# A change to a kernel

A Trainium2 kernel in Tile. Each change is traced through the code before it is run; then its result is given, and at the end why.

## The inputs

From the reference program:

~~~python
D_MODEL = 1024
BATCH = 1
SEQ = 256
DEPTH = 2
CHUNK = 64
Q_BLOCK = 128
EPS = 1e-6
GLA_HEADS = 4
GLA_DK = 64
GLA_DV = 128
GLA_RANK = 16
GLA_TAU = 16.0
DSA_HEADS = 4
DSA_HD = 128
IDX_HEADS = 8
IDX_HD = 64
TOPK_MAX = 256
DIFF_HEADS = 4
DIFF_HD = 64
BR_W = 512
N_BRANCH = 3
SIZES = [
    GLA_HEADS * GLA_DK, GLA_HEADS * GLA_DK, GLA_HEADS * GLA_DV, GLA_RANK, BR_W,
    DSA_HEADS * DSA_HD, DSA_HEADS * DSA_HD, DSA_HEADS * DSA_HD,
    IDX_HEADS * IDX_HD, IDX_HD, IDX_HEADS, BR_W,
    DIFF_HEADS * 2 * DIFF_HD, DIFF_HEADS * 2 * DIFF_HD, DIFF_HEADS * 2 * DIFF_HD, BR_W,
    N_BRANCH * D_MODEL,
]
N_IN = int(sum(SIZES))
SPLIT_AT = [int(s) for s in np.cumsum(SIZES)[:-1]]
kernel_name = "hybrid_gla_dsa_diff_chunk_causal"
F32 = jnp.float32
_drawn_inputs = setup_inputs
def setup_inputs(seed: int = 0) -> dict:
    key = jax.random.key(seed)
    ks = jax.random.split(key, 16)
    nrm = jax.random.normal
    L = DEPTH
    return {
        "x": nrm(ks[0], (BATCH, SEQ, D_MODEL), F32),
        "norm_g": 1.0 + 0.02 * nrm(ks[1], (L, D_MODEL), F32),
        "w_in": nrm(ks[2], (L, D_MODEL, N_IN), F32) * D_MODEL ** -0.5,
        "gla_wa2": nrm(ks[3], (L, GLA_RANK, GLA_HEADS * GLA_DK), F32) * GLA_RANK ** -0.5,
        "gla_ba": 1.0 + 0.1 * nrm(ks[4], (L, GLA_HEADS * GLA_DK), F32),
        "gla_norm_g": 1.0 + 0.02 * nrm(ks[5], (L, GLA_DV), F32),
        "dsa_qn_g": 1.0 + 0.02 * nrm(ks[6], (L, DSA_HD), F32),
        "dsa_kn_g": 1.0 + 0.02 * nrm(ks[7], (L, DSA_HD), F32),
        "diff_qn_g": 1.0 + 0.02 * nrm(ks[8], (L, DIFF_HD), F32),
        "diff_kn_g": 1.0 + 0.02 * nrm(ks[9], (L, DIFF_HD), F32),
        "diff_lq1": 0.1 * nrm(ks[10], (L, DIFF_HD), F32),
        "diff_lk1": 0.1 * nrm(ks[11], (L, DIFF_HD), F32),
        "diff_lq2": 0.1 * nrm(ks[12], (L, DIFF_HD), F32),
        "diff_lk2": 0.1 * nrm(ks[13], (L, DIFF_HD), F32),
        "w_br": nrm(ks[14], (L, N_BRANCH, BR_W, D_MODEL), F32) * BR_W ** -0.5,
        "w_out": nrm(ks[15], (L, D_MODEL, D_MODEL), F32) * D_MODEL ** -0.5,
    }
def setup_inputs(seed=0):
    import zlib
    import numpy as np
    out = dict(_drawn_inputs(seed))
    spreads = {}
    factors = {'gla_norm_g': 5.429,
     'dsa_qn_g': 8.0,
     'dsa_kn_g': 8.0,
     'diff_qn_g': 6.161,
     'diff_kn_g': 6.248,
     'diff_lq1': 3.288,
     'diff_lk1': 4.727,
     'diff_lq2': 8.0,
     'diff_lk2': 8.0}
    for name, (base, spread) in spreads.items():
        noise = np.random.default_rng([zlib.crc32(name.encode()), seed]).standard_normal(out[name].shape)
        drawn = base * np.exp(spread * noise) if base else spread * noise
        out[name] = __import__('jax').numpy.asarray(drawn.astype(out[name].dtype))
    for name, factor in factors.items():
        out[name] = (out[name] * factor).astype(out[name].dtype)
    return out
~~~

## The kernel

This version passes the check below. Parts that the changes do not touch are left out, as marked.

~~~python
import math
from contextlib import ExitStack, contextmanager
import concourse.bass as bass
import concourse.tile as tile
from concourse import mybir
from concourse._compat import with_exitstack
from concourse.hw_specs import get_hw_spec
F32 = mybir.dt.float32
F32R = mybir.dt.float32r
BF16 = mybir.dt.bfloat16
AF = mybir.ActivationFunctionType
OP = mybir.AluOpType
AX = mybir.AxisListType.X
PSUM = bass.MemoryType.PSUM
L, T, D, BR = 2, 256, 1024, 512
P = 128
NOSYNC = mybir.DependencyInfo(mybir.DependencyClass.NoSync, mybir.DependencyReason.DATA)
CH = 512
KD8 = D // P
EPS = 1e-6
SMALL = 104
TOPK = 64
HALVES = ((slice(0, 64), slice(64, 128)), (slice(64, 128), slice(0, 64)))
NEG = -1e30
MASKED = -3.0e38
TAKEN = -3.4028234e38
COL = dict(gq=0, gk=256, gv=512, ga=1024, gz=1040, bq=1552, bk=2064, bv=2576, iq=3088, ik=3600,
           iw=3664, bz=3672, cq=4184, ck=4696, cv=5208, cz=5720, gate=6232)
PAIRS = {"A": ("gate2", "gate3"), "B": ("gate5", "gate1")}
ORDER = ["bq", "cq", "ck", "gate4", "cz", "bk", "cv", "gq", "iq", "B1", "gv", "B5", "bv", "B2", "B6", "gz", "B4",
         "A1", "A5", "B3", "bz", "gate0", "B7", "A2", "A6", "p20", "p00", "A4", "p21", "A3", "A7", "p10", "p01",
         "p11", "out00", "out10", "out01", "out11"]
NAMES = [n for c in ORDER if c[0] not in PAIRS for n in (c,)] + [n for c in PAIRS.values() for n in c]
def units_of(c):
    return 2 if c[0] == "p" or c.startswith("out") else 4
UNIT, NUNIT = {}, 0
for _c in NAMES:
    UNIT[_c] = NUNIT
    NUNIT += units_of(_c)
PLAN, USE = [], {}
BLOCKS = {"1": (0, 0), "2": (0, 2), "3": (1, 2)}
SUMS = {"5": "t1", "6": "t2", "4": "t4", "7": "t3"}
def plan():
    for c in ORDER:
        if c[0] not in PAIRS:
            entries = [("unit", UNIT[c] + i) for i in range(units_of(c))]
        elif c[1] in BLOCKS:
            n, a = BLOCKS[c[1]]
            entries = [("unit", UNIT[PAIRS[c[0]][n]] + a + i) for i in range(2)]
        else:
            entries = [(SUMS[c[1]], c[0], i) for i in range(2)]
        USE[c] = list(range(len(PLAN), len(PLAN) + len(entries)))
        PLAN.extend(entries)
plan()
NPLAN = len(PLAN)
SUMS_AHEAD, SUMS_ADD = {"t1": 12, "t3": 12}, 4
POOL_LO = []
def columns(*widths):
    at, res = 0, {}
    for name, w in widths:
        res[name] = (at, at + w)
        at += w
    return res, at
PK, NPK = columns(("ind", 2), ("qg", L), ("kg", L), ("dqg", L), ("dkg", L), ("glag", L))
PT, NPT = columns(("m0", P), ("m1", P), ("lam", L * 4 * 64))
HOLD = 3
MERGE_WAIT = 0
WARM = 12
AHEAD1 = (0, 2)
Y = dict(sm0=0, qk0=1, qk=3, dsa0=6, dec0=7, diff0=0, gla0=0, att0=6, top=1,
         blog=12, bpT=11, by=14, clog=4, cpT=2, cy=2, za=17, q2=5, st=30, go=9, sums=0)
BUFS = dict(w2=8, kp=28, w4=8, ev=2, raw=4, wt=5, ahead=21)
@with_exitstack
def trunk(ctx: ExitStack, tc: tile.TileContext, x0, x1, units, wsmall, pack, ptmp, wa2b, out):
    nc = tc.nc
    V, A, G = nc.vector, nc.scalar, nc.gpsimd
    class Tensor:
        chained, last = False, None
        def put(self, i):
            if not self.chained:
                self.last = i
            elif self.last is not None:
                tc.add_manual_dep(i.ins, self.last.ins.name, NOSYNC, reason="order")
            return i
        def matmul(self, *a, **k):
            return self.put(nc.tensor.matmul(*a, **k))
        def transpose(self, *a, **k):
            return self.put(nc.tensor.transpose(*a, **k))
    TE = Tensor()
    cp = ctx.enter_context(tc.tile_pool(name="cp", bufs=1))
    wp = ctx.enter_context(tc.tile_pool(name="wp", bufs=1))
    sp = ctx.enter_context(tc.tile_pool(name="sp", bufs=1))
    pp = ctx.enter_context(tc.tile_pool(name="pp", bufs=4, space=PSUM))
    cnt = [0]
    def nm(s):
        cnt[0] += 1
        return f"{s}_{cnt[0]}"
    def w2(shape, dt=F32, n="w2"):
        return sp.tile(shape, dt, tag="w2", bufs=BUFS["w2"], name=nm(n))
    def ev(shape, dt=F32, n="ev"):
        return sp.tile(shape, dt, tag="ev", bufs=BUFS["ev"], name=nm(n))
    def kp(shape, dt=F32, n="kp"):
        return sp.tile(shape, dt, tag="kp", bufs=BUFS["kp"], name=nm(n))
    def w4(shape, dt=F32, n="w4"):
        return sp.tile(shape, dt, tag="w4", bufs=BUFS["w4"], name=nm(n))
    def tiny(w, n="t"):
        return sp.tile([P, w], F32, tag="tiny", bufs=24, name=nm(n))
    def pj(shape, n="pj"):
        return pp.tile(shape, F32, tag="pj", bufs=4, name=nm(n))
    def at(shape, n="at"):
        return pp.tile(shape, F32, tag="at", bufs=4, name=nm(n))
    half = cp.tile([P, 16], F32, name="half")
    warm = cp.tile([P, 16], F32, name="warm")
    hTh = cp.tile([P, KD8, T], F32R, name="hTh")
    hTl = cp.tile([P, KD8, T], F32R, name="hTl")
    xe = cp.tile([P, D + P + L * KD8], F32, name="xe")
    xs = (xe[:, :D], cp.tile([P, D], F32, name="x"))
    HV = [slice(h * 512, h * 512 + 512) for h in range(2)]
    ident, gT = xe[:, D:D + P], xe[:, D + P:]
    pk = cp.tile([P, NPK], F32, name="pk")
    wah = cp.tile([P, L, 256], F32R, name="wah")
    wal = cp.tile([P, L, 256], F32R, name="wal")
    def pkc(name, a=0, b=None):
        s, e = PK[name]
        return pk[:, s + a:(e if b is None else s + b)]
    def ptc(pt, name, a=0, b=None):
        s, e = PT[name]
        return pt[:, s + a:(e if b is None else s + b)]
    class Stream:
        def __init__(self):
            self.raws, self.made, self.splits, self.after, self.sums = [], [], {}, {}, {}
        def hold(self, j, evac):
            if j in self.splits:
                for a, b in zip(self.splits[j], evac):
                    if b is not None:
                        tc.add_manual_dep(a.ins, b.ins.name, NOSYNC, reason="order")
            else:
                self.after[j] = evac
        def load(self):
            j = len(self.raws)
            l, (what, *arg) = j // NPLAN, PLAN[j % NPLAN]
            if what != "unit":
                self.raws.append(self.sums[l, "t3" if what == "t3" else "t1", *arg])
                return
            raw = wp.tile([P, 1024], F32, tag="raw", bufs=BUFS["raw"], name=nm("raw"))
            self.loaded = nc.sync.dma_start(raw, units[l * NUNIT + arg[0]])
            self.raws.append(raw)
        def add(self, l, what, pair, i):
            one, two = PAIRS[pair]
            u = l * NUNIT + (UNIT[two] + 2 if what in ("t2", "t3") else UNIT[one] + (2 if what == "t4" else 0))
            G.dma_start(self.sums[l, "t3" if what == "t3" else "t1", pair, i], units[u + i], accum_op=OP.add)
        def begin_sums(self, j):
            for what, ahead in SUMS_AHEAD.items():
                for n, adds in ((j + ahead, False), (j + ahead - SUMS_ADD, True)):
                    if n >= L * NPLAN or PLAN[n % NPLAN][0] != what:
                        continue
                    l, (_, pair, i) = n // NPLAN, PLAN[n % NPLAN]
                    if adds:
                        self.add(l, what, pair, i)
                    else:
                        t = self.sums[l, what, pair, i] = w4([P, 1024], F32, "sum")
                        order(nc.sync.dma_start(t, units[l * NUNIT + UNIT[PAIRS[pair][1]] + i]), self.loaded)
        def tiles(self):
            hi = wp.tile([P, 1024], F32R, tag="whi", bufs=BUFS["wt"], name=nm("whi"))
            lo = wp.tile([P, 1024], F32R, tag="wlo", bufs=BUFS["wt"], name=nm("wlo"))
            self.made.append((hi.rearrange("p (k n) -> p k n", k=2), lo.rearrange("p (k n) -> p k n", k=2)))
            return hi, lo
        def split(self):
            j = len(self.made)
            self.begin_sums(j)
            raw, (hi, lo) = self.raws[j], self.tiles()
            what, *arg = PLAN[j % NPLAN]
            a = A.activation(hi, raw, AF.Copy)
            if j % NPLAN in POOL_LO:
                self.splits[j] = (a,)
                for h in HV:
                    G.tensor_sub(lo[:, h], raw[:, h], hi[:, h].bitcast(F32))
            else:
                self.splits[j] = (a, V.tensor_sub(lo, raw, hi.bitcast(F32)))
            if what in ("t1", "t2"):
                self.add(j // NPLAN, "t2" if what == "t1" else "t4", *arg)
            if j in self.after:
                self.hold(j, self.after[j])
        def need(self, i, ahead=None):
            ahead = BUFS["ahead"] if ahead is None else ahead
            while len(self.made) < min(L * NPLAN, i + 1 + ahead):
                if len(self.raws) == len(self.made):
                    self.load()
                self.split()
            return self.made[i]
    ws = Stream()
    class Flow:
        def __init__(self):
            self.tasks, self.done = [], set()
        def start(self, gen, wait, need=()):
            self.tasks.append([wait, set(need), gen])
        def pump(self):
            for task in list(self.tasks):
                if not task[1] <= self.done:
                    continue
                if task[0] > 0:
                    task[0] -= 1
                    continue
                TE.chained = True
                try:
                    task[0] = next(task[2]) - 1
                except StopIteration:
                    self.tasks.remove(task)
                TE.chained = False
        def until(self, marks):
            while not marks <= self.done:
                self.pump()
    flow = Flow()
    def mm3(ps, lh, ll, rh, rl, first, last):
        TE.matmul(ps, lh, rh, start=first, stop=False)
        TE.matmul(ps, lh, rl, start=False, stop=False)
        TE.matmul(ps, ll, rh, start=False, stop=last)
    def rstd(ss, n, dim):
        v, r = tiny(n, "v"), tiny(n, "r")
        G.tensor_scalar(v, ss, 1.0 / dim, EPS, op0=OP.mult, op1=OP.add)
        G.tensor_tensor(r, v, half[:, :n], op=OP.pow)
        return r
    def split(ps, shape, n, mk=None):
        mk = mk or w2
        hi, lo = mk(shape, F32R, n + "h"), mk(shape, F32R, n + "l")
        A.activation(hi, ps, AF.Copy)
        V.tensor_sub(lo, ps, hi.bitcast(F32))
        return hi, lo
    ss = [cp.tile([P, 2], F32, name=f"ss{t}") for t in range(2)]
    def order(a, b):
        tc.add_manual_dep(a.ins, b.ins.name, NOSYNC, reason="order")
    def sumsq_v(t, hf):
        junk = w2([P, 512], F32, "junk")
        xh = xs[t][:, HV[hf]]
        return V.tensor_tensor_reduce(junk, xh, xh, scale=1.0 / D, scalar=0.0, op0=OP.mult, op1=OP.add,
                               accum_out=ss[t][:, hf:hf + 1])
    def sumsq(t, hf):
        junk = w2([P, 512], BF16, "junk")
        return A.activation(junk, xs[t][:, HV[hf]], AF.Square, scale=1.0 / math.sqrt(D), accum_out=ss[t][:, hf:hf + 1])
    def norm_scale(t):
        v, r = tiny(1, "v"), tiny(1, "r")
        a = V.scalar_tensor_tensor(v, ss[t][:, 0:1], EPS, ss[t][:, 1:2], op0=OP.add, op1=OP.add)
        return r, a, G.tensor_tensor(r, v, half[:, :1], op=OP.pow)
    def norm_half(t, hf, r, on_act=False):
        ps = [at([P, 2, P], "hps") for _ in range(2)]
        h = w2([P, 512], F32, "h")
        x = xs[t][:, HV[hf]]
        a = A.activation(h, x, AF.Copy, scale=r) if on_act else V.tensor_scalar_mul(h, x, r)
        for j in range(4):
            TE.transpose(ps[j % 2][:, j // 2], h[:, j * P:(j + 1) * P], ident)
        return ps, a
    def evac(l, t, k, ps):
        tt = slice(t * P, t * P + P)
        g = gT[:, l * KD8 + k:l * KD8 + k + 1]
        src = ps[k // 4][k % 2][:, k % 4 // 2]
        return (A.activation(hTh[:, k, tt], src, AF.Copy, scale=g),
                V.scalar_tensor_tensor(hTl[:, k, tt], src, g, hTh[:, k, tt].bitcast(F32),
                                       op0=OP.mult, op1=OP.subtract))
    def norm_in(l, t):
        r, v, _ = norm_scale(t)
        if t == 0:
            ws.hold(l * NPLAN + 1, (None, v))
        ps = [norm_half(t, hf, r, t in (0,))[0] for hf in range(2)]
        for k in range(KD8):
            e = evac(l, t, k, ps)
        if t == 0:
            ws.hold(l * NPLAN + HOLD, e)
        return e
    def project(jobs):
        for ps, lhs, u, r, nk, ts in jobs:
            for i in r:
                wh, wl = ws.need(u[i])
                for kk in range(2):
                    k = 2 * i + kk
                    for t in ts:
                        mm3(ps[t], *lhs(k, t), wh[:, kk], wl[:, kk], k == 0, k == nk - 1)
                    flow.pump()
    def hT(k, t):
        return hTh[:, k, t * P:(t + 1) * P], hTl[:, k, t * P:(t + 1) * P]
    def accs(c):
        return [pj([P, CH], c) for _ in range(2)]
    def use(l, key):
        return [l * NPLAN + i for i in USE[key]]
    def proj(c, u, lhs=hT):
        ps = accs(c)
        project([(ps, lhs, u, range(len(u)), 2 * len(u), (0, 1))])
        return ps
    def proj_first(l):
        p0, p1 = accs(ORDER[0]), accs(ORDER[1])
        u0, u1 = use(l, ORDER[0]), use(l, ORDER[1])
        n = AHEAD1[l > 0]
        project([(p0, hT, u0, range(4), KD8, (0,)), (p1, hT, u1, range(n), KD8, (0,)),
                 (p0, hT, u0, range(4), KD8, (1,))])
        yield p0
        project([(p1, hT, u1, range(n), KD8, (1,)), (p1, hT, u1, range(n, 4), KD8, (0, 1))])
        yield p1
    def headnorm(ps, nh, dh):
        sq = ev([P, CH], F32, "sq")
        A.activation(sq, ps, AF.Square)
        ss = tiny(nh, "ss")
        V.tensor_reduce(ss, sq.rearrange("p (h d) -> p h d", h=nh), axis=AX, op=OP.add)
        r = rstd(ss, nh, dh)
        n = ev([P, CH], F32, "qn")
        V.tensor_tensor(n.rearrange("p (h d) -> p h d", h=nh), ps.rearrange("p (h d) -> p h d", h=nh),
                        r.unsqueeze(2).to_broadcast([P, nh, dh]), op=OP.mult)
        return n
    def transposed(n):
        ps = at([P, 4, P], "qkT")
        for b in range(4):
            TE.transpose(ps[:, b], n[:, b * P:(b + 1) * P], ident)
        return ps
    def qkT(n, gain, hi, lo):
        ps = transposed(n)
        A.activation(hi, ps, AF.Copy, scale=gain)
        V.scalar_tensor_tensor(lo, ps, gain, hi.bitcast(F32), op0=OP.mult, op1=OP.subtract)
    def silu2(ps, n):
        th = ev([P, CH], F32, "th")
        A.activation(th, ps, AF.Tanh, scale=0.5)
        o = kp([P, CH], F32, n)
        V.scalar_tensor_tensor(o, th, 1.0, ps, op0=OP.add, op1=OP.mult)
        return o
    def yT(y, gain=None):
        ps = at([P, 4, P], "yT")
        for b in range(4):
            TE.transpose(ps[:, b], y[:, b * P:(b + 1) * P], ident)
        if gain is None:
            hl = split(ps, [P, 4, P], "yT", kp)
        else:
            hl = kp([P, 4, P], F32R, "yTh"), kp([P, 4, P], F32R, "yTl")
            A.activation(hl[0], ps, AF.Copy, scale=gain)
            V.scalar_tensor_tensor(hl[1], ps, gain, hl[0].bitcast(F32), op0=OP.mult, op1=OP.subtract)
        return [[a[:, k] for k in range(4)] for a in hl]
    m01 = cp.tile([P, 2, P], F32R, name="m01")
    gains = cp.tile([P, 2 * L], F32, name="gains")
    nlam = cp.tile([P, L], F32, name="nlam")
    def constants():
# ... lines 337 to 347 left out
        for l in range(L):
            li = 0.8 - 0.6 * math.exp(-0.3 * l)
            e = tiny(2, "lame")
            for i in range(2):
                pr = sp.tile([P, 64], F32, tag="lamp", bufs=2, name=nm("lamp"))
# ... lines 353 to 362 left out
    ps = pj([P, CH], "idle")
    for _ in range(WARM):
# ... lines 365 to 368 left out
    for _ in range(3):
# ... lines 370 to 372 left out
    last = {}
    def chain(e, ins):
        if e in last:
            order(ins, last[e])
        last[e] = ins
    wt = [ws.tiles() for _ in range(4)]
    def hi(j, h, e):
        c, dst, src = slice(512 * h, 512 * h + 512), wt[j][0], ws.raws[j]
        chain(e, A.activation(dst[:, c], src[:, c], AF.Copy) if e == "A" else G.tensor_copy(dst[:, c], src[:, c]))
    def lo(j, h, e):
        c, (a, b) = slice(512 * h, 512 * h + 512), wt[j]
        chain(e, (V if e == "V" else G).tensor_sub(b[:, c], ws.raws[j][:, c], a[:, c].bitcast(F32)))
    def scale(t):
        r, a, b = norm_scale(t)
        chain("V", a)
        chain("G", b)
        return r
    def scaled(t, r):
        res = []
        for hf in range(2):
            ps, a = norm_half(t, hf, r, hf == 1)
            chain("VA"[hf], a)
            res.append(ps)
        return res
    def evacs(t, ps, *ks):
        for k in ks:
            a, b = evac(0, t, k, ps)
            chain("A", a)
            chain("V", b)
# ... lines 402 to 432 left out
    for l in range(L):
# ... lines 434 to 438 left out
        tts = [slice(t * P, t * P + P) for t in range(2)]
        def cq_task(mark, ps, dst):
            n = headnorm(ps, 8, 64)
            yield Y["qk"]
            ps, gain = transposed(n), gains[:, L + l:L + l + 1]
            for c, (own, other) in enumerate(HALVES):
                A.activation(dst[c][own], ps[own], AF.Copy, scale=gain[own])
            for c, (own, other) in enumerate(HALVES):
                V.scalar_tensor_tensor(dst[c][other], ps[own], gain[own], dst[c][own].bitcast(F32),
                                       op0=OP.mult, op1=OP.subtract)
            flow.done.add(mark)
        def ck_task(mark, ps, tt):
            n = headnorm(ps, 8, 64)
            yield Y["qk"]
            ps, gain = transposed(n), pkc("dkg", l, l + 1)
            for c, (own, other) in enumerate(HALVES):
                A.activation(ckT[c][own, :, tt], ps[own], AF.Copy, scale=gain[own])
                V.scalar_tensor_tensor(ckT[2 + c][own, :, tt], ps[own], gain[own], ckT[c][own, :, tt].bitcast(F32),
                                       op0=OP.mult, op1=OP.subtract)
                A.activation(ckT[c][other, :, tt], ps[own], AF.Copy, scale=gain[own])
            flow.done.add(mark)
        def qk_task(mark, ps, nh, dh, gain, hi, lo):
            n = headnorm(ps, nh, dh)
            yield Y["qk"]
            qkT(n, gain, hi, lo)
            flow.done.add(mark)
        smT = (sp.tile([P, T], F32R, tag="smh", bufs=1, name=nm("smh")),
               sp.tile([P, T], F32R, tag="sml", bufs=1, name=nm("sml")))
        ikT = (sp.tile([P, T], F32R, tag="ikh", bufs=1, name=nm("ikh")),
               sp.tile([P, T], F32R, tag="ikl", bufs=1, name=nm("ikl")))
        iws = sp.tile([P, 2, 8], F32, tag="iws", bufs=4, name=nm("iws"))
        def load_small():
            wsr = w4([P, KD8 * SMALL], F32, "wsr")
            nc.sync.dma_start(wsr, wsmall[l])
            for h in range(2):
                r = wsr[:, h * 4 * SMALL:(h + 1) * 4 * SMALL]
                hi, lo = (kp([P, 4 * SMALL], F32R, n) for n in ("wsh", "wsl"))
                A.activation(hi, r, AF.Copy)
                V.tensor_sub(lo, r, hi.bitcast(F32))
                small.extend([a[:, k * SMALL:(k + 1) * SMALL] for a in (hi, lo)] for k in range(4))
# ... lines 479 to 498 left out
        def project_T(c):
            for bp in range(2):
                ps = pj([P, 2, T], c)
                for j in range(2):
                    cb = slice((2 * bp + j) * P, (2 * bp + j + 1) * P)
                    for k in range(KD8):
                        wh, wl = ws.need(use(l, c)[k // 2])
                        mm3(ps[:, j], wh[:, k % 2, cb], wl[:, k % 2, cb], hTh[:, k], hTl[:, k], k == 0, k == KD8 - 1)
                        if k % 4 == 3:
                            flow.pump()
                yield ps
        def split_iq(ps):
            even, odd = w2([P, 2, T], F32R, "iqe"), w2([P, 2, T], F32R, "iqo")
            A.activation(even[0:64], ps[0:64], AF.Copy)
            A.activation(odd[64:P], ps[64:P], AF.Copy)
            V.tensor_sub(even[64:P], ps[0:64], even[0:64].bitcast(F32))
            V.tensor_sub(odd[0:64], ps[64:P], odd[64:P].bitcast(F32))
            return even, odd
        def dsa_index(t):
            S = (t + 1) * P
            acc = sp.tile([P, T], F32, tag="acc", bufs=2, name=nm("acc"))
            first = True
            per = CH // S
            for half_ in range(2):
                for b0 in range(0, 4, per):
                    ps = at([P, per, S], "dots")
                    for j in range(per):
                        b = b0 + j
                        q = iqT[b // 2][half_]
                        TE.matmul(ps[:, j], q[:, b % 2, tts[t]], ikT[0][:, :S], start=True, stop=False)
                        TE.matmul(ps[:, j], q[:, b % 2, tts[t]], ikT[1][:, :S], start=False, stop=True)
                    rl = w2([P, per, S], F32, "relu")
                    A.activation(rl, ps, AF.Relu)
                    for j in range(per):
                        h = 2 * (b0 + j) + half_
                        w = iws[:, t, h:h + 1]
                        if first:
                            V.tensor_scalar(acc[:, :S], rl[:, j], w, 0.0, op0=OP.mult, op1=OP.add)
                        else:
                            V.scalar_tensor_tensor(acc[:, :S], rl[:, j], w, acc[:, :S], op0=OP.mult, op1=OP.add)
                        first = False
                    yield 1
            V.memset(acc[0:64, S - 64:S], MASKED)
            work = sp.tile([P, T], F32, tag="work", bufs=2, name=nm("work"))
            src = acc
            for r in range(TOPK // 8):
                m8 = tiny(8, "m8")
                V.max(m8, src[:, :S])
                V.match_replace(work[:, :S], m8, src[:, :S], TAKEN)
                src = work
                yield Y["top"]
            ns = sp.tile([P, T], BF16, tag="ns", bufs=2, name=nm("ns"))
            nf = sp.tile([P, T], BF16, tag="nf", bufs=1, name=nm("nf"))
            V.tensor_tensor(ns[:, :S], work[:, :S], acc[:, :S], op=OP.is_equal)
            V.tensor_scalar(nf[:, :S], acc[:, :S], 0.0, 0.0, op0=OP.mult, op1=OP.not_equal)
            V.tensor_max(ns[:, :S], ns[:, :S], nf[:, :S])
            V.memset(ns[0:64, S - 64:S], 1.0)
            notsel[t] = ns
        def softmax_rows(ps, j, S, p, negm, sums, i):
            A.activation(p, ps[:, j], AF.Exp, bias=negm[:, i:i + 1], accum_out=sums[:, i:i + 1])
        def av(pT, vs, t):
            o = at([P, 4, P], "av")
            for h in range(4):
                hs = slice(h * P, h * P + P)
                for s in range(t + 1):
                    mm3(o[:, h], *pT[h][s], vs[s][0][:, hs], vs[s][1][:, hs], s == 0, s == t)
            return o
        def transposed_probs(pt, h0, per, t, pT):
            ps = at([P, per, t + 1, P], "pT")
            for j in range(per):
                for s in range(t + 1):
                    TE.transpose(ps[:, j, s], pt[:, j, s * P:(s + 1) * P], ident)
            hi, lo = split(ps, [P, per, t + 1, P], "pT")
            for j in range(per):
                pT[h0 + j] = [(hi[:, j, s], lo[:, j, s]) for s in range(t + 1)]
        def dsa_attend(t):
            S = (t + 1) * P
            per = CH // S
            sums, negm = tiny(4, "sums"), tiny(4, "negm")
            pT, prob = {}, {}
            for h0 in range(0, 4, per):
                ps = at([P, per, S], "blog")
                for j in range(per):
                    mm3(ps[:, j], bqT[t][0][:, h0 + j], bqT[t][1][:, h0 + j], bkT[0][:, h0 + j, :S],
                        bkT[1][:, h0 + j, :S], True, True)
                V.scalar_tensor_tensor(ps, notsel[t][:, :S].unsqueeze(1).to_broadcast([P, per, S]), NEG, ps,
                                       op0=OP.mult, op1=OP.add)
                V.tensor_reduce(negm[:, h0:h0 + per], ps, axis=AX, op=OP.max, negate=True)
                prob[h0] = w2([P, per, S], F32, "bp")
                for j in range(per):
                    softmax_rows(ps, j, S, prob[h0][:, j], negm, sums, h0 + j)
                yield 1
            rs = tiny(4, "rs")
            V.reciprocal(rs, sums)
            for h in range(4):
                p = prob[h // per * per][:, h % per]
                V.tensor_scalar_mul(p, p, rs[:, h:h + 1])
            yield Y["blog"]
            for h0 in range(0, 4, per):
                ps = at([P, per, t + 1, P], "pT")
# ... lines 599 to 619 left out
                V.scalar_tensor_tensor(y, o.rearrange("p j t -> p (j t)"), 0.5, val["bz"][hp], op0=OP.mult, op1=OP.mult)
# ... lines 621 to 628 left out
        def dsa_task():
            flow.start(dsa_out(), Y["by"], {"bp0", "bp1", "bv", "bz"})
            yield from dsa_index(0)
            flow.start(dsa_attend(0), Y["att0"], {"bq0", "bk0"})
            yield from dsa_index(1)
            flow.start(dsa_attend(1), Y["att0"], {"bq1", "bk0", "bk1"})
        def diff_task(t):
            S = (t + 1) * P
            per = CH // S
            sums, negm = tiny(8, "sums"), tiny(8, "negm")
            ratio, c1 = tiny(4, "ratio"), tiny(4, "c1")
            pT, prob = {}, {}
            for h0 in range(0, 4, per):
                for c in range(2):
                    i0 = c * 4 + h0
                    ps = at([P, per, S], "clog")
                    for j in range(per):
                        h = h0 + j
                        q = cqT[t][c]
                        TE.matmul(ps[:, j], q[:, h], ckT[c][:, h, :S], start=True, stop=False)
                        TE.matmul(ps[:, j], q[:, h], ckT[2 + c][:, h, :S], start=False, stop=True)
                    V.memset(ps[0:64, :, S - 64:], NEG)
                    V.tensor_reduce(negm[:, i0:i0 + per], ps, axis=AX, op=OP.max, negate=True)
                    p = w2([P, per, S], F32, "cp")
                    for j in range(per):
                        softmax_rows(ps, j, S, p[:, j], negm, sums, i0 + j)
                    prob[h0, c] = p
                    yield 1
                hh = slice(h0, h0 + per)
                r2 = tiny(4, "r2")
                V.reciprocal(r2[:, :per], sums[:, 4 + h0:4 + h0 + per])
                V.scalar_tensor_tensor(ratio[:, hh], r2[:, :per], nlam[:, l:l + 1], sums[:, hh],
                                       op0=OP.mult, op1=OP.mult)
                V.reciprocal(c1[:, hh], sums[:, hh])
                for j in range(per):
                    V.scalar_tensor_tensor(prob[h0, 0][:, j], prob[h0, 1][:, j], ratio[:, h0 + j:h0 + j + 1],
                                           prob[h0, 0][:, j], op0=OP.mult, op1=OP.add)
            yield Y["clog"]
            for h0 in range(0, 4, per):
                transposed_probs(prob[h0, 0], h0, per, t, pT)
                yield 1
            yield Y["cpT"]
            o = av(pT, val["cv"], t)
            ss = tiny(4, "ss")
            junk = w2([P, CH], F32, "junk")
            for h in range(4):
                A.activation(junk[:, h * P:(h + 1) * P], o[:, h], AF.Square, scale=c1[:, h:h + 1],
                             accum_out=ss[:, h:h + 1])
            r = rstd(ss, 4, 128)
            f = tiny(4, "f")
            V.scalar_tensor_tensor(f, r, 0.5 * (1.0 - li), c1, op0=OP.mult, op1=OP.mult)
            y = w2([P, CH], F32, "yc")
            for h in range(4):
                hs = slice(h * P, h * P + P)
                V.scalar_tensor_tensor(y[:, hs], o[:, h], f[:, h:h + 1], val["cz"][t][:, hs], op0=OP.mult, op1=OP.mult)
            yield Y["cy"]
            yTs[2, t] = yT(y)
            flow.done.add(f"y2{t}")
        Es, kd, q2T = [], [], []
        decay = tiny(4, "decay")
        def decay_task():
            za = at([P, 2, 256], "za")
            for t in range(2):
                mm3(za[:, t], smT[0][:, tts[t]], smT[1][:, tts[t]], wah[:, l], wal[:, l], True, True)
            ab = w2([P, 2, 256], F32, "ab")
            A.activation(ab, za, AF.Abs)
            A.activation(ab, ab, AF.Exp, scale=-1.0)
            A.activation(ab, ab, AF.Ln, bias=1.0)
            la = w2([P, 2, 256], F32, "la")
            V.scalar_tensor_tensor(la, za, 0.0, ab, op0=OP.min, op1=OP.subtract)
            lah, lal = split(la, [P, 2, 256], "la")
            yield Y["za"]
            dec = at([P, 4], "dec")
            for h in range(4):
                for c in range(2):
                    TE.matmul(dec[c * 64:c * 64 + 64, h:h + 1], la[:, 1, h * 64:h * 64 + 64],
                              pkc("ind", c, c + 1), start=True, stop=True)
            A.activation(decay, dec, AF.Exp, scale=1.0 / 16.0)
            for t in range(2):
                Dp = at([P, 2, 256], "D")
                for c in range(2):
                    TE.matmul(Dp[:, c], m01[:, c], lah[:, t], start=True, stop=False)
                    TE.matmul(Dp[:, c], m01[:, c], lal[:, t], start=False, stop=True)
                E = kp([P, 2, 256], F32, "E")
                G.memset(E[64:P, 0], 0.0)
                A.activation(E[0:64, 0], Dp[0:64, 0], AF.Exp, scale=1.0 / 16.0)
                A.activation(E[:, 1], Dp[:, 1], AF.Exp, scale=1.0 / 16.0)
                Es.append(E)
                yield 1
            flow.done.add("dec")
        def gqk_task(ps_):
            q2s = []
            for t, ps in enumerate(ps_):
                q2 = kp([P, 4, 2, 64], F32, "q2")
                G.memset(q2[0:64, :, 1], 0.0)
                G.memset(q2[64:P, :, 0], 0.0)
                A.activation(q2[0:64, :, 0], ps[0:64, 0:256].rearrange("p (h d) -> p h d", h=4), AF.Copy)
                A.activation(q2[64:P, :, 1], ps[64:P, 0:256].rearrange("p (h d) -> p h d", h=4), AF.Copy)
                kf = w2([P, 4, 2, 64], F32, "kf")
                for c in range(2):
                    V.tensor_mul(kf[:, :, c], ps[:, 256:512].rearrange("p (h d) -> p h d", h=4),
                                 Es[t][:, c].rearrange("p (h d) -> p h d", h=4))
                kd.append(split(kf, [P, 4, 2, 64], "kd", kp))
                q2s.append(q2)
            yield Y["q2"]
            for t in range(2):
                qps = at([P, 4, P], "q2T")
                for h in range(4):
                    TE.transpose(qps[:, h], q2s[t][:, h].rearrange("p c d -> p (c d)"), ident)
                q2T.append(split(qps, [P, 4, P], "q2T", kp))
                yield 1
            flow.done.add("gq")
        def gla_task():
            carry = None
            S, o = [], []
            for t in range(2):
                sps = at([P, 4, P], "state")
                for h in range(4):
                    lh = kd[t][0][:, h].rearrange("p c d -> p (c d)")
                    ll = kd[t][1][:, h].rearrange("p c d -> p (c d)")
                    hs = slice(h * P, h * P + P)
                    mm3(sps[:, h], lh, ll, val["gv"][t][0][:, hs], val["gv"][t][1][:, hs], True, True)
                if t == 0:
                    carry = w2([P, 4, P], F32, "carry")
                    A.activation(carry[0:64], sps[64:P], AF.Copy)
                    A.activation(carry[64:P], sps[64:P], AF.Copy)
                    S.append(split(sps, [P, 4, P], "S"))
                else:
                    sd = w2([P, 4, P], F32, "sd")
                    V.tensor_tensor(sd, carry, decay.unsqueeze(2).to_broadcast([P, 4, P]), op=OP.mult)
                    V.tensor_tensor(sd, sps, sd, op=OP.add)
                    S.append(split(sd, [P, 4, P], "S"))
                yield 1
            ys = []
            for t in range(2):
                yield 1
                o = at([P, 4, P], "go")
                for h in range(4):
                    mm3(o[:, h], q2T[t][0][:, h], q2T[t][1][:, h], S[t][0][:, h], S[t][1][:, h], True, True)
                ss = tiny(4, "ss")
                junk = w2([P, CH], F32, "junk")
                for h in range(4):
                    A.activation(junk[:, h * P:(h + 1) * P], o[:, h], AF.Square, scale=0.125, accum_out=ss[:, h:h + 1])
                r = rstd(ss, 4, 128)
                f = tiny(4, "f")
                V.tensor_scalar_mul(f, r, 0.125 * 0.5)
                y = w2([P, CH], F32, "ya")
                for h in range(4):
                    hs = slice(h * P, h * P + P)
                    V.scalar_tensor_tensor(y[:, hs], o[:, h], f[:, h:h + 1], val["gz"][t][:, hs], op0=OP.mult, op1=OP.mult)
                ys.append(y)
            for t in range(2):
                yield Y["go"]
                yTs[0, t] = yT(ys[t], pkc("glag", l, l + 1))
                flow.done.add(f"y0{t}")
        notsel, val, th, mT = {}, {}, {}, {}
        bpT = [[w4([P, 4, T], F32R, "bpT") for _ in range(2)], [w2([P, 4, P], F32R, "bpT") for _ in range(2)]]
        flow.done.clear()
        cqT = [[kp([P, 4, P], F32R, "cq") for _ in range(2)] for _ in range(2)]
        ckT = [w4([P, 4, T], F32R, "ck") for _ in range(4)]
        for c, (own, other) in enumerate(HALVES):
            G.memset(ckT[2 + c][other].bitcast(F32), 0.0)
        heads = {
            "bq": (4, 128, gains[:, l:l + 1], bqT),
            "bk": (4, 128, pkc("kg", l, l + 1), [[a[:, :, tt] for a in bkT] for tt in tts]),
        }
        def merge_task(n, m):
            for t in range(2):
                ps = at([P, 4, P], "mT")
                for k in range(4):
                    TE.transpose(ps[:, k], m[t][:, k * P:(k + 1) * P], ident)
                hi, lo = kp([P, 4, P], F32R, "mTh"), kp([P, 4, P], F32R, "mTl")
                merged[:] = (A.activation(hi, ps, AF.Copy, scale=0.5),
                             V.scalar_tensor_tensor(lo, ps, 0.5, hi.bitcast(F32), op0=OP.mult, op1=OP.subtract))
                mT[n, t] = (hi, lo)
                yield 1
        def branch(c):
            b, n = int(c[1]), int(c[2])
            flow.until({f"y{b}{t}" for t in range(2)})
            pb = proj(c, use(l, c), lambda k, t: (yTs[b, t][0][k], yTs[b, t][1][k]))
            if n not in ms:
                ms[n] = [kp([P, CH], F32, "m") for _ in range(2)]
            for t, m in enumerate(ms[n]):
                g = th.pop((2 * b + n, t))
                if b == 2:
                    V.scalar_tensor_tensor(m, g, 1.0, pb[t], op0=OP.add, op1=OP.mult)
                else:
                    V.scalar_tensor_tensor(g, g, 1.0, pb[t], op0=OP.add, op1=OP.mult)
                    V.tensor_add(m, m, g)
            if b == 1:
                flow.start(merge_task(n, ms[n]), MERGE_WAIT)
        ms = {}
        def rows(a):
            return a.rearrange("p (k n) -> p k n", k=4)
        def block(i, j):
            return [a[:, 4 * j:4 * j + 4, tts[i]] for a in (hTh, hTl)]
        S4 = []
        def sums_task():
            f32 = [[a.bitcast(F32) for a in block(i, j)] for i, j in ((0, 0), (0, 1), (1, 0), (1, 1))]
            a11, a12, a21, a22 = f32
            def made(f):
                S4.append(split(f, [P, 4, P], "s",
                                lambda shape, dt, n: sp.tile(shape, dt, tag="s4", bufs=8, name=nm(n))))
            def difference(a, b):
                f, e = w2([P, 4, P], F32, "sf"), w2([P, 4, P], F32, "se")
                V.tensor_sub(f, a[0], b[0])
                V.tensor_sub(e, a[1], b[1])
                V.tensor_add(f, f, e)
                return f
            f = difference(a21, a22)
            made(f)
            yield 1
            for a, op in ((a11, V.tensor_sub), (a12, V.tensor_add)):
                g = w2([P, 4, P], F32, "sf")
                op(g, f, a[0])
                op(g, g, a[1])
                made(g)
                f = g
                yield 1
            made(difference(a11, a21))
        class Pair:
            def __init__(self, name):
                self.name, self.c = name, {}
            def tile(self, i, j):
                self.c[i, j] = th[int(PAIRS[self.name][j][4]), i] = kp([P, CH], F32, "gate")
                return self.c[i, j]
            def product(self, q):
                lhs = dict(zip("1234567", (block(0, 0), block(0, 1), S4[2], block(1, 1), S4[0], S4[1], S4[3])))[q]
                ps = pj([P, CH], "q" + q)
                for i, u in enumerate(use(l, self.name + q)):
                    wh, wl = ws.need(u)
                    for kk in range(2):
                        k = 2 * i + kk
                        mm3(ps, lhs[0][:, k], lhs[1][:, k], wh[:, kk], wl[:, kk], k == 0, k == 3)
                    flow.pump()
                return ps
            def step(self, q):
                if q == "1":
                    for i, j in ((0, 1), (0, 0), (1, 1), (1, 0)):
                        self.tile(i, j)
                c11, c12, c21, c22 = (self.c[i, j] for i in range(2) for j in range(2))
                done, ps = (), self.product(q)
                if q == "1":
                    A.activation(c12, ps, AF.Copy)
                elif q == "2":
                    V.tensor_add(c11, ps, c12)
                    done = (c11,)
                elif q == "5":
                    A.activation(c22, ps, AF.Copy)
                elif q == "6":
                    V.tensor_add(c12, ps, c12)
                    V.tensor_sub(c22, c22, c12)
                elif q == "4":
                    V.tensor_add(c21, ps, c12)
                elif q == "3":
                    V.tensor_add(c12, ps, c22)
                    done = (c12,)
                else:
                    V.tensor_add(c21, ps, c21)
                    V.tensor_sub(c22, c22, ps)
                    done = (c21, c22)
                for c in done:
                    A.activation(c, c, AF.Tanh, scale=0.5)
        flow.start(dsa_task(), Y["dsa0"], {"iq", "iw"})
        flow.start(decay_task(), Y["dec0"], {"iw"})
        for t in range(2):
            flow.start(diff_task(t), Y["diff0"], {"cq0", "cq1", "ck0", "ck1", "cv", "cz"})
        flow.start(gla_task(), Y["gla0"], {"gq", "gv", "gz"})
        flow.start(sums_task(), Y["sums"], {"bk0"})
        firsts = proj_first(l)
        pairs = {}
        for c in ORDER:
            if c[0] in PAIRS:
                if c[0] not in pairs:
                    pairs[c[0]] = Pair(c[0])
                pairs[c[0]].step(c[1])
                continue
            if c.startswith("out"):
                break
            if c[0] == "p":
                branch(c)
                continue
            if c == "bz":
                val["bz"] = [silu2(ps.rearrange("p j t -> p (j t)"), "bz") for ps in project_T("bz")]
                flow.done.add("bz")
                continue
            if c == "iq":
                iqT = [split_iq(ps) for ps in project_T(c)]
                flow.done.add(c)
                continue
            ps_ = next(firsts) if c in ORDER[:2] else proj(c, use(l, c))
            if c == "bq":
                with ExitStack() as behind:
                    for i in (last[e] for e in "AV") if l == 0 else merged:
                        behind.enter_context(tc.issue_after(i.ins))
                    load_small()
                    if l == 0:
                        constants()
                flow.start(small_task(), Y["sm0"])
            if c in heads:
                nh, dh, gain, dst = heads[c]
                for t in range(2):
                    flow.start(qk_task(f"{c}{t}", ps_[t], nh, dh, gain, *dst[t]), Y["qk0"])
            elif c == "cq":
                for t in range(2):
                    flow.start(cq_task(f"{c}{t}", ps_[t], cqT[t]), Y["qk0"])
            elif c == "ck":
                for t in range(2):
                    flow.start(ck_task(f"{c}{t}", ps_[t], tts[t]), Y["qk0"])
            elif c == "gq":
                flow.start(gqk_task(ps_), 0, {"dec"})
            elif c.startswith("gate"):
                for t in range(2):
                    th[int(c[4]), t] = kp([P, CH], F32, "gate")
                    A.activation(th[int(c[4]), t], ps_[t], AF.Tanh, scale=0.5)
            elif c[1] == "v":
                val[c] = [split(ps, [P, CH], c, kp) for ps in ps_]
                flow.done.add(c)
            else:
                val[c] = [silu2(ps, c) for ps in ps_]
                flow.done.add(c)
        po = {(n, t): pj([P, CH], "out") for n in range(2) for t in range(2)}
        po_end = at([P, 256], "out") if l + 1 == L else None
        for h, n, t in ((0, 0, 0), (0, 0, 1), (0, 1, 0), (0, 1, 1), (1, 0, 0), (1, 1, 0), (1, 0, 1), (1, 1, 1)):
            cols = [(po[n, t], slice(0, CH))]
            if (l, n, t) == (L - 1, 1, 1):
                cols = [(po[n, t][:, :256], slice(0, 256)), (po_end, slice(256, CH))]
            for ps, c in cols:
                for k in range(4):
                    wh, wl = ws.need(use(l, f"out{n}{h}")[k // 2])
                    hi, lo = mT[h, t]
                    mm3(ps, hi[:, k], lo[:, k], wh[:, k % 2, c], wl[:, k % 2, c],
                        h == 0 and k == 0, h == 1 and k == 3)
                    if k % 2:
# ... lines 963 to 969 left out
                else:
                    square = (sumsq_v if (t, n) == (0, 1) else sumsq)(t, n)
                    if (t, n) == (1, 1):
                        order(square, behind[0])
                    if n == 1:
                        behind = norm_in(l + 1, t)
@contextmanager
def matmul_gap(ns):
    spec = get_hw_spec("TRN2")
    kept, spec.PE_FULL_CLOCK_PASS_GAP_NS = spec.PE_FULL_CLOCK_PASS_GAP_NS, ns
    try:
        yield
    finally:
        spec.PE_FULL_CLOCK_PASS_GAP_NS = kept
# ... lines 984 to 988 left out
    def unit(w):
        n, m = w.shape
        return w.reshape(2, P, m).transpose(1, 0, 2).reshape(P, 2 * m)
# ... lines 992 to 1013 left out
    def put(name, a):
        dst, (s, e) = (pack, PK[name]) if name in PK else (ptmp, PT[name])
        dst[:, s:e] = a
# ... lines 1017 to 1034 left out
def kernel(**inputs):
# ... lines 1036 to 1040 left out
    for name, a in _lay_out(inputs).items():
        a = np.ascontiguousarray(a)
        arrays[f"in_{name}"] = a
        args.append(nc.dram_tensor(f"in_{name}", a.shape, mybir.dt.from_np(a.dtype), kind="ExternalInput").ap())
    out = nc.dram_tensor("out", (T, D), F32, kind="ExternalOutput").ap()
# ... lines 1046 to 1050 left out
~~~

## The check

Each version is built for the chip and then run in the instruction-level simulator with its race detector on. The run must end, and the outputs must be finite and agree with the reference within bounds. A version can fail by a data race, a semaphore race, a deadlock, NaN or inf, wrong values, a read of memory that it has not written, or a refusal by the build. The simulator fills memory that was never written with NaN and refuses most reads of bytes that still belong to an earlier tile. Tile gives a tile its slot at its first write; tiles of one tag take their slots in the order in which the code first writes them, while other ready work may be reordered; a deadlock over slots is found when the kernel is built.

## Change 1, to the kernel above

~~~diff
--- before.py
+++ after.py
@@ -26,11 +26,11 @@
 TAKEN = -3.4028234e38
 COL = dict(gq=0, gk=256, gv=512, ga=1024, gz=1040, bq=1552, bk=2064, bv=2576, iq=3088, ik=3600,
            iw=3664, bz=3672, cq=4184, ck=4696, cv=5208, cz=5720, gate=6232)
-PAIRS = {"A": ("gate2", "gate3"), "B": ("gate5", "gate1")}
-ORDER = ["bq", "cq", "ck", "gate4", "cz", "bk", "cv", "gq", "iq", "B1", "gv", "B5", "bv", "B2", "B6", "gz", "B4",
-         "A1", "A5", "B3", "bz", "gate0", "B7", "A2", "A6", "p20", "p00", "A4", "p21", "A3", "A7", "p10", "p01",
-         "p11", "out00", "out10", "out01", "out11"]
-NAMES = [n for c in ORDER if c[0] not in PAIRS for n in (c,)] + [n for c in PAIRS.values() for n in c]
+PAIRS = {"A": ("gate2", "gate3"), "B": ("gate5", "gate1"), "C": ("gate4", "cz")}
+ORDER = ["bq", "cq", "ck", "bk", "C1", "C5", "gq", "C2", "cv", "C6", "iq", "gv", "C4", "C3", "C7", "B1", "B5", "bv",
+         "B2", "B6", "gz", "A1", "B4", "gate0", "A5", "B3", "bz", "B7", "p00", "A2", "A6", "p20", "A4",
+         "p21", "A3", "A7", "p10", "p01", "p11", "out00", "out10", "out01", "out11"]
+NAMES = [c for c in ORDER if c[0] not in PAIRS] + [n for c in PAIRS.values() for n in c]
 def units_of(c):
     return 2 if c[0] == "p" or c.startswith("out") else 4
 UNIT, NUNIT = {}, 0
@@ -67,9 +67,9 @@
 MERGE_WAIT = 0
 WARM = 12
 AHEAD1 = (0, 2)
-Y = dict(sm0=0, qk0=1, qk=3, dsa0=6, dec0=7, diff0=0, gla0=0, att0=6, top=1,
-         blog=12, bpT=11, by=14, clog=4, cpT=2, cy=2, za=17, q2=5, st=30, go=9, sums=0)
-BUFS = dict(w2=8, kp=28, w4=8, ev=2, raw=4, wt=5, ahead=21)
+Y = dict(sm0=1, qk0=1, qk=3, dsa0=5, dec0=7, diff0=0, gla0=0, att0=8, top=2, blog=8, bpT=12, by=14, clog=5,
+         cpT=2, cy=4, za=8, q2=12, st=30, go=9, sums=31)
+BUFS = dict(w2=6, kp=28, w4=9, ev=2, raw=4, wt=5, ahead=21)
 @with_exitstack
 def trunk(ctx: ExitStack, tc: tile.TileContext, x0, x1, units, wsmall, pack, ptmp, wa2b, out):
     nc = tc.nc
@@ -257,7 +257,7 @@
                 V.scalar_tensor_tensor(hTl[:, k, tt], src, g, hTh[:, k, tt].bitcast(F32),
                                        op0=OP.mult, op1=OP.subtract))
     def norm_in(l, t):
-        r, v, _ = norm_scale(t)
+        r, v, last["norm"] = norm_scale(t)
         if t == 0:
             ws.hold(l * NPLAN + 1, (None, v))
         ps = [norm_half(t, hf, r, t in (0,))[0] for hf in range(2)]
@@ -677,6 +677,8 @@
             r = rstd(ss, 4, 128)
             f = tiny(4, "f")
             V.scalar_tensor_tensor(f, r, 0.5 * (1.0 - li), c1, op0=OP.mult, op1=OP.mult)
+            while "cz" not in flow.done:
+                yield 1
             y = w2([P, CH], F32, "yc")
             for h in range(4):
                 hs = slice(h * P, h * P + P)
@@ -787,7 +789,9 @@
         cqT = [[kp([P, 4, P], F32R, "cq") for _ in range(2)] for _ in range(2)]
         ckT = [w4([P, 4, T], F32R, "ck") for _ in range(4)]
         for c, (own, other) in enumerate(HALVES):
-            G.memset(ckT[2 + c][other].bitcast(F32), 0.0)
+            z = G.memset(ckT[2 + c][other].bitcast(F32), 0.0)
+            if l:
+                order(z, last["norm"])
         heads = {
             "bq": (4, 128, gains[:, l:l + 1], bqT),
             "bk": (4, 128, pkc("kg", l, l + 1), [[a[:, :, tt] for a in bkT] for tt in tts]),
@@ -806,16 +810,17 @@
             b, n = int(c[1]), int(c[2])
             flow.until({f"y{b}{t}" for t in range(2)})
             pb = proj(c, use(l, c), lambda k, t: (yTs[b, t][0][k], yTs[b, t][1][k]))
-            if n not in ms:
+            first = n not in ms
+            if first:
                 ms[n] = [kp([P, CH], F32, "m") for _ in range(2)]
             for t, m in enumerate(ms[n]):
                 g = th.pop((2 * b + n, t))
-                if b == 2:
+                if first:
                     V.scalar_tensor_tensor(m, g, 1.0, pb[t], op0=OP.add, op1=OP.mult)
                 else:
                     V.scalar_tensor_tensor(g, g, 1.0, pb[t], op0=OP.add, op1=OP.mult)
                     V.tensor_add(m, m, g)
-            if b == 1:
+            if c == [x for x in ORDER if x[0] == "p" and x[2] == c[2]][-1]:
                 flow.start(merge_task(n, ms[n]), MERGE_WAIT)
         ms = {}
         def rows(a):
@@ -850,8 +855,23 @@
             def __init__(self, name):
                 self.name, self.c = name, {}
             def tile(self, i, j):
-                self.c[i, j] = th[int(PAIRS[self.name][j][4]), i] = kp([P, CH], F32, "gate")
-                return self.c[i, j]
+                self.c[i, j] = kp([P, CH], F32, "gate")
+                if self.gate(j):
+                    th[int(PAIRS[self.name][j][4]), i] = self.c[i, j]
+            def gate(self, j):
+                return PAIRS[self.name][j].startswith("gate")
+            def finish(self, i, j):
+                c = self.c[i, j]
+                if self.gate(j):
+                    A.activation(c, c, AF.Tanh, scale=0.5)
+                    return
+                t = ev([P, CH], F32, "th")
+                A.activation(t, c, AF.Tanh, scale=0.5)
+                V.scalar_tensor_tensor(c, t, 1.0, c, op0=OP.add, op1=OP.mult)
+                if i:
+                    name = PAIRS[self.name][j]
+                    val[name] = [self.c[i, j] for i in range(2)]
+                    flow.done.add(name)
             def product(self, q):
                 lhs = dict(zip("1234567", (block(0, 0), block(0, 1), S4[2], block(1, 1), S4[0], S4[1], S4[3])))[q]
                 ps = pj([P, CH], "q" + q)
@@ -872,7 +892,7 @@
                     A.activation(c12, ps, AF.Copy)
                 elif q == "2":
                     V.tensor_add(c11, ps, c12)
-                    done = (c11,)
+                    done = ((0, 0),)
                 elif q == "5":
                     A.activation(c22, ps, AF.Copy)
                 elif q == "6":
@@ -882,19 +902,19 @@
                     V.tensor_add(c21, ps, c12)
                 elif q == "3":
                     V.tensor_add(c12, ps, c22)
-                    done = (c12,)
+                    done = ((0, 1),)
                 else:
                     V.tensor_add(c21, ps, c21)
                     V.tensor_sub(c22, c22, ps)
-                    done = (c21, c22)
-                for c in done:
-                    A.activation(c, c, AF.Tanh, scale=0.5)
+                    done = ((1, 0), (1, 1))
+                for i, j in done:
+                    self.finish(i, j)
         flow.start(dsa_task(), Y["dsa0"], {"iq", "iw"})
         flow.start(decay_task(), Y["dec0"], {"iw"})
         for t in range(2):
-            flow.start(diff_task(t), Y["diff0"], {"cq0", "cq1", "ck0", "ck1", "cv", "cz"})
+            flow.start(diff_task(t), Y["diff0"], {"cq0", "cq1", "ck0", "ck1", "cv"})
         flow.start(gla_task(), Y["gla0"], {"gq", "gv", "gz"})
-        flow.start(sums_task(), Y["sums"], {"bk0"})
+        flow.start(sums_task(), Y["sums"])
         firsts = proj_first(l)
         pairs = {}
         for c in ORDER:
~~~

### Trace

1. Hunks in order.
 - `PAIRS` gains C = (gate4, cz). `ORDER` is rearranged, and `NAMES`, `UNIT` and `PLAN` follow from it.
 - `Y` changes task delays. `BUFS` takes w2 from 8 to 6 and w4 from 8 to 9.
 - `norm_in` stores the pow instruction in `last["norm"]`.
 - `diff_task` loops until cz is done, holding `o` (PSUM tag at).
 - In layer 1 the ckT memsets get an order edge.
 - `branch` uses `first`, and starts the merge after the last p of each n.
 - `Pair.tile`, `gate`, `finish` and `step` learn a silu column, using tag ev.
 - `diff_task` drops its cz need, and `sums_task` drops its bk0 need.

2. Plan indices. bq 0-3, cq 4-7, ck 8-11, bk 12-15, C1 16-17, C5 18-19, gq 20-23, C2 24-25, cv 26-29, C6 30-31, iq 32-35, gv 36-39, C4 40-41, C3 42-43, C7 44-45, B1 46-47, B5 48-49, bv 50-53, B2, B6 56-57, gz 58-61, A1 62-63, B4 64-65, gate0 66-69, A5 70-71, B3, bz 74-77, B7 78-79, p00, A2, A6, p20, A4 88-89, p21, A3, A7 94-95, then p10, p01, p11 and outs to 109. The sum is 48 + 42 + 12 + 8 = 110, with every name counted once in `NAMES`.

3. Is S4 filled before C1? `product` builds the whole tuple, so `S4[3]` must exist even for q = "1". With wait 31, pumps 1-31 count down, and pumps 32, 33, 34 and 35 make the four entries. Layer 0 pumps: bq 16, cq 8, ck 8, bk 8 = 40. Layer 1: bq 8+4+8 = 20, cq 4+4, ck 8, bk 8 = 44. Both reach 35, so there is no IndexError. The task reads hT, whose layer 1 writes are emitted by `norm_in` before the loop body; `bk0` never guarded those bytes.

4. Are the weight sums created in time? `t, units` are created at j = pos-12 and added at pos-8. For C5 that is j = 6 and 7, then 10 and 11. The first four splits are made by `ws.tiles()` without `begin_sums`, so j starts at 4 and 6 is reached. C7 (44) creates at 32; B5 at 36, A5 at 58, B7 at 66, A7 at 82. Layer 1's C5 (128) creates at 116. Each pair keeps t1, t2, t4 order (5, 6, 4), which the in-place accumulation in `add` needs.

5. Recurrences of `step`. C runs 1,5,2,6,4,3,7; B and A run the same order. Step 2 reads c12 before step 6 rewrites it, 4 reads it after 6, and 3 overwrites it after 4. Every tile is written before it is read.

6. cz value. `finish` computes t = tanh(0.5c), then c = (t+1)·c, which equals `silu2`. `val[name]` is set when i = 1, at step 7, after (0,1) was finished at step 3. `flow.done.clear()` runs per layer, so no stale cz mark survives. The loop in `diff_task` ends after C7, which is main-line work; the first `flow.until` comes later, at p00.

7. w4 with 9 slots. In the printed lines, first writes run: ckT[2], ckT[3], C t1 ×2, wsr (soon free), C t3 ×2, ckT[0], ckT[1], B t1 ×2. That is a tenth live tile at j = 37. Does it deadlock? C t1's last readers are splits 40 and 41, which need wt slots from units 35 and 36, and those matmuls need no B sum. So C t1 frees and B t1 proceeds. A t1 (58, 59) comes after splits 41 and 44, which free slots. B t3 (66, 67) comes after split 45, which frees another. bpT is written far later, when ckT is free: bpT 2 + A t1 2 + B t3 2 + A t3 2 = 8, without bkT. At the layer boundary, C t1 2 + two ckT + wsr = 5. No cycle appears; the unseen writes of bpT lie in `dsa_attend`.

8. w2 with 6 slots, the tightest change. Count pumps from cv done.
 - Pumps 1-4 write the diff probabilities: two for t = 0, four for t = 1. The combine frees each c = 1 tile, leaving three.
 - iqT's first two tiles follow pump 6, and pT of t = 0 comes at pump 8. The t = 0 probability is freed by its transposes, which need only PSUM.
 - At pump 10 t = 1 writes its first pT pair and transposes one of the two remaining probabilities, which frees a slot; the other's transposes come at pump 11. Then iqT's other two tiles want slots, while iqT 2, pT(0) 2, one tile of the pT(1a) pair and the last probability hold all six.

9. Can pT(0) be freed then? `av` for t = 0 is chained behind gv's first matmuls. Those need two pj slots; of four, only the second iq projection is pinned by the waiting iqT write, so gv starts, `av` runs, and iqT gets its slots. Next come `junk` and pT(1b), with iqT 4 + pT(1a) 2 held. iqT waits for `dsa_index`, whose relu tiles come later in the order, so it cannot help. pT(1a) is read by `av` of t = 1 for h = 0, 1 only; those matmuls do not read pT(1b). Their `o` takes a third at slot beside o(0) and the pT(1b) PSUM tile, and the dots start at pump 16, after this `o` at pump 14. So pT(1a) frees, `junk` and one of the pair get slots, `junk` frees after its Squares, and the other follows. Tight, but acyclic on the printed lines.

10. PSUM at: both `o` tiles are kept until cz. Two slots remain for the dots tiles, each evacuated by work that does not depend on cz. C4, C3 and C7 use pj, so cz is reachable.

11. kp, 28 slots. Around unit 62: kd 4, q2T 4, gv 4, gz 2, bv 4, y2 4, gate4 2, three of B and one of A = 28, bqT not counted. `gla_task` then frees kd and gv without needing kp. At p00: bv 4, bz 2, y0 4, y2 4, A 4, B 4, gate4 2, gate0 2, m 2 = 28. It fits, and p00 frees gate0.

12. Space: 9·4096 + 6·2048 = 49152 bytes, as 8·4096 + 8·2048 = 49152. Unchanged.

13. `branch`. n = 0 runs p00, p20, p10; n = 1 runs p21, p01, p11. The first of each writes m, the others add, and the merge starts after p10 and p11. Gates 0, 4, 2 and 5, 1, 3 are all in `th` by then. gate4 comes from C, since `tile` stores it when `gate(j)` holds.

14. Order edge: `last["norm"]` and the memset are both on GpSimd, and the pow does not depend on ckT. It exists before layer 1, because `norm_in(1, t)` runs at the end of layer 0. ev gains two short tiles only. The new Vector and Scalar operands are SBUF float32 tiles, which the Trainium skill's PSUM and ScalarE rules leave free.

15. `_lay_out` is left out; whether it lays C's blocks by walking `PAIRS` cannot be seen, though `UNIT` and `NAMES` are shared. Numerically, one recursion step on hi/lo-split float32 operands is already used for four gates, and cz adds the same size of error.

16. Weighing. No race is introduced in printed lines, since dependencies run through tiles. The riskiest place is w2 at six slots, where iqT, pT and junk compete; it is closed by `mm3(o[:, h], *pT[h][s]` reading only the first pair for h = 0, 1. A slot deadlock stays the leading alternative, then wrong values through the unseen layout. The forecast is a pass.

Verdict before the run: it passes the check (chance of passing: 80 in 100).

### Result

The version passed the check. It also gave the right result on a Trainium2 chip.

## Why change 1 passed

A near version deadlocked:

~~~text
DeadlockException: Deadlock detected!
Tile gate_550_2244 (needed by I-2721, InstTensorTensor from kernel.py::889) is waiting for a slot of tag 'kp' of pool 'sp' (bufs=24); all of that tag's slots are held by bvh_483_1974, bvh_485_1978, bvl_484_1975, bvl_486_1979, bz_611_2500, bz_617_2562, gate_231_861, gate_232_863, gate_411_1662, gate_412_1663, gate_413_1664, gate_414_1665, gate_549_2243, gate_551_2245, gate_636_2663, gate_637_2665, yTh_386_1530, yTh_404_1631, yTh_614_2532, yTh_634_2653, yTl_387_1531, yTl_405_1632, yTl_615_2533, yTl_635_2654.
[cut]
~~~

From that version to this one (the hunks that bear on the fault; 11 others are left out):

~~~diff
--- before.py
+++ after.py
@@ -27,9 +27,9 @@
 COL = dict(gq=0, gk=256, gv=512, ga=1024, gz=1040, bq=1552, bk=2064, bv=2576, iq=3088, ik=3600,
            iw=3664, bz=3672, cq=4184, ck=4696, cv=5208, cz=5720, gate=6232)
-PAIRS = {"A": ("gate2", "gate3"), "B": ("gate5", "gate1")}
-ORDER = ["bq", "cq", "ck", "gate4", "cz", "bk", "cv", "gq", "iq", "B1", "gv", "B5", "bv", "B2", "B6", "gz", "B4",
-         "A1", "A5", "B3", "bz", "gate0", "B7", "A2", "A6", "p20", "p00", "A4", "p21", "A3", "A7", "p10", "p01",
-         "p11", "out00", "out10", "out01", "out11"]
-NAMES = [n for c in ORDER if c[0] not in PAIRS for n in (c,)] + [n for c in PAIRS.values() for n in c]
+PAIRS = {"A": ("gate2", "gate3"), "B": ("gate5", "gate1"), "C": ("gate4", "cz")}
+ORDER = ["bq", "cq", "ck", "bk", "C1", "C5", "gq", "C2", "cv", "C6", "iq", "gv", "C4", "C3", "C7", "B1", "B5", "bv",
+         "B2", "B6", "gz", "A1", "B4", "gate0", "A5", "B3", "bz", "B7", "p00", "A2", "A6", "p20", "A4",
+         "p21", "A3", "A7", "p10", "p01", "p11", "out00", "out10", "out01", "out11"]
+NAMES = [c for c in ORDER if c[0] not in PAIRS] + [n for c in PAIRS.values() for n in c]
 def units_of(c):
     return 2 if c[0] == "p" or c.startswith("out") else 4
@@ -68,7 +68,7 @@
 WARM = 12
 AHEAD1 = (0, 2)
-Y = dict(sm0=0, qk0=1, qk=3, dsa0=6, dec0=7, diff0=0, gla0=0, att0=6, top=1,
-         blog=12, bpT=11, by=14, clog=4, cpT=2, cy=2, za=17, q2=5, st=30, go=9, sums=0)
-BUFS = dict(w2=4, kp=24, w4=8, ev=2, raw=4, wt=5, ahead=21)
+Y = dict(sm0=1, qk0=1, qk=3, dsa0=5, dec0=7, diff0=0, gla0=0, att0=8, top=2, blog=8, bpT=12, by=14, clog=5,
+         cpT=2, cy=4, za=8, q2=12, st=30, go=9, sums=31)
+BUFS = dict(w2=6, kp=28, w4=9, ev=2, raw=4, wt=5, ahead=21)
 @with_exitstack
 def trunk(ctx: ExitStack, tc: tile.TileContext, x0, x1, units, wsmall, pack, ptmp, wa2b, out):
~~~

The change could most easily break in the `kp` slots. It moves p's, gates and Pair steps around each other, and each holds `kp` tiles.

The near version's message shows the failure. `gate_550` is A's second tile, c11, first written by `V.tensor_add(c11, ps, c12)` in A2. All 24 slots were held: bv 4, bz 2, y tiles 8, and ten gates (gate4 2, B 4, A's c12 and c22, gate0 2). In its order A2 precedes p20 and p00. The gate4 and gate0 tiles are freed only by reads in those branches, which come later, so likely the wait closes on them. bv and bz wait for `dsa_out`, which is partly left out.

Here one line keeps room. It is `kp=28`. `ORDER` also places `"p00", "A2"`: p00's `scalar_tensor_tensor` reads gate0 before c11 is first written, but m's two tiles take gate0's place. Counting the same kinds of tile, p00 peaks at 26: bv 4, bz 2, y0 4, y2 4, A 2, B 4, gate4 2, gate0 2, m 2. With gate0 gone c11 makes 25.

The kernel before the change has the old order as well; `kp=28` protected it, since c11 makes 25 there. By this count the new order on 24 slots would not fit at p00 (not run). The slot rule comes from the message and Tile's first-write rule.

The trace in hindsight. Step 11 decided it: it counts `kp` against 28 at p00. One part is false: "A 4" and "= 28". At p00 only A's c12 and c22 are written; c11 comes with A2 and c21 with A4, so A is 2 and the total 26. The conclusion that it fits holds. Step 14's "ev gains two short tiles only" is also false, though harmless: before the change `silu2` wrote two ev tiles for cz, and `finish` now writes two in their place, so the number is unchanged. Step 16 named w2 at six slots as the riskiest place; the near version's message points at `kp`.

The passing run settles the doubts left by steps 7, 8 and 9 over slot cycles, and step 15's over `_lay_out`, which rested on left-out lines, as did step 7's bpT writes in `dsa_attend`. The chip's right result is reported separately.

To carry over. When a change reorders projections that share a slot tag, recount the tiles already first-written at each new position, and check that the reads which free old tiles come before the write that needs a slot or do not depend on it.
